# A change to a kernel

A Trainium2 kernel in raw Bass. Each change is traced through the code before it is run; then its result is given, and at the end why.

## The inputs

From the reference program:

~~~python
D_MODEL = 1024
BATCH = 1
SEQ = 512
DEPTH = 1
NORM_EPS = 1e-6
NEG_INF = -1e30
TOP_BONUS = 1e9
NUM_BUCKETS = 32
T5_MAX_DISTANCE = 128
NSA_HEADS = 8
NSA_KV_GROUPS = 2
NSA_HEAD_DIM = 64
CMP_LEN = 32
CMP_STRIDE = 16
SEL_BLOCK = 64
SEL_TOPK = 16
WINDOW = 512
NSA_Q_BLOCK = 128
NSA_WIDTH = NSA_HEADS * NSA_HEAD_DIM
NSA_KV_WIDTH = NSA_KV_GROUPS * NSA_HEAD_DIM
N_NSA_BRANCH = 3
GLA_HEADS = 4
GLA_KEY_DIM = 64
GLA_VAL_DIM = 128
GLA_GATE_RANK = 16
GLA_GATE_TAU = 16.0
GLA_CHUNK = 64
MOBA_HEADS = 8
MOBA_HEAD_DIM = 64
MOBA_BLOCK = 256
MOBA_TOPK = 3
MOBA_Q_BLOCK = 32
MOBA_WIDTH = MOBA_HEADS * MOBA_HEAD_DIM
N_BRANCHES = 3
FFN_HIDDEN = ((8 * D_MODEL + 3 * 256 - 1) // (3 * 256)) * 256
D_IN = sum(SPLIT_SIZES)
kernel_name = 'hybrid_nsa_gla_moba_block'
_drawn_inputs = setup_inputs
def setup_inputs(seed: int = 0) -> dict:
    key = jax.random.key(seed)
    ks = jax.random.split(key, 22)
    L, dk = DEPTH, NSA_HEAD_DIM
    def nrm(k, shape, scale):
        return jax.random.normal(k, shape, jnp.float32) * scale
    return {
        'x': nrm(ks[0], (BATCH, SEQ, D_MODEL), 1.0),
        'rel_bias': nrm(ks[1], (NUM_BUCKETS, NSA_HEADS + MOBA_HEADS), 0.2),
        'norm_mix_pre': 1.0 + nrm(ks[2], (L, D_MODEL), 0.02),
        'norm_mix_post': 1.0 + nrm(ks[3], (L, D_MODEL), 0.02),
        'norm_ffn_pre': 1.0 + nrm(ks[4], (L, D_MODEL), 0.02),
        'norm_ffn_post': 1.0 + nrm(ks[5], (L, D_MODEL), 0.02),
        'w_in': nrm(ks[6], (L, D_MODEL, D_IN), D_MODEL ** -0.5),
        'nsa_pe_k': nrm(ks[7], (L, CMP_LEN, dk), 0.1),
        'nsa_pe_v': nrm(ks[8], (L, CMP_LEN, dk), 0.1),
        'nsa_cmp_k_w1': nrm(ks[9], (L, CMP_LEN * dk, dk), (CMP_LEN * dk) ** -0.5),
        'nsa_cmp_k_w2': nrm(ks[10], (L, dk, dk), dk ** -0.5),
        'nsa_cmp_v_w1': nrm(ks[11], (L, CMP_LEN * dk, dk), (CMP_LEN * dk) ** -0.5),
        'nsa_cmp_v_w2': nrm(ks[12], (L, dk, dk), dk ** -0.5),
        'gla_gate_w2': nrm(ks[13], (L, GLA_GATE_RANK, GLA_HEADS * GLA_KEY_DIM), GLA_GATE_RANK ** -0.5),
        'gla_gate_b': nrm(ks[14], (L, GLA_HEADS * GLA_KEY_DIM), 0.1),
        'gla_norm': 1.0 + nrm(ks[15], (L, GLA_VAL_DIM), 0.02),
        'w_branch_a': nrm(ks[16], (L, NSA_WIDTH, D_MODEL), NSA_WIDTH ** -0.5),
        'w_branch_b': nrm(ks[17], (L, GLA_HEADS * GLA_VAL_DIM, D_MODEL), (GLA_HEADS * GLA_VAL_DIM) ** -0.5),
        'w_branch_c': nrm(ks[18], (L, MOBA_WIDTH, D_MODEL), MOBA_WIDTH ** -0.5),
        'w_out': nrm(ks[19], (L, D_MODEL, D_MODEL), D_MODEL ** -0.5),
        'w_ffn_in': nrm(ks[20], (L, D_MODEL, 2 * FFN_HIDDEN), D_MODEL ** -0.5),
        'w_ffn_out': nrm(ks[21], (L, FFN_HIDDEN, D_MODEL), FFN_HIDDEN ** -0.5),
    }
def setup_inputs(seed=0):
    import zlib
    import numpy as np
    out = dict(_drawn_inputs(seed))
    spreads = {}
    factors = {'norm_mix_post': 3.635,
     'norm_ffn_pre': 3.462,
     'norm_ffn_post': 16.234,
     'nsa_pe_k': 34.768,
     'gla_norm': 3.809,
     'rel_bias': 2.716,
     'nsa_pe_v': 4.48}
    for name, (base, spread) in spreads.items():
        noise = np.random.default_rng([zlib.crc32(name.encode()), seed]).standard_normal(out[name].shape)
        drawn = base * np.exp(spread * noise) if base else spread * noise
        out[name] = jnp.asarray(drawn.astype(out[name].dtype))
    for name, factor in factors.items():
        out[name] = (out[name] * factor).astype(out[name].dtype)
    return out
~~~

## The kernel

This version passes the check below. Parts that the changes do not touch are left out, as marked.

~~~python
from contextlib import ExitStack
import numpy as np
import concourse.bass as bass
from concourse import mybir
F32 = mybir.dt.float32
F32R = mybir.dt.float32r
BF16 = mybir.dt.bfloat16
U16 = mybir.dt.uint16
U8 = mybir.dt.uint8
ALU = mybir.AluOpType
ACT = mybir.ActivationFunctionType
AX = mybir.AxisListType
P = 128
SEQ, D = 512, 1024
NT = SEQ // P
KD = D // P
# ... lines 17 to 20 left out
CHUNK = 1024
RAW_SLOTS, SPLIT_SLOTS = 4, 2
A_Q, A_KC, A_VC, A_KS, A_VS, A_KW, A_VW, A_G = 0, 512, 640, 768, 896, 1024, 1152, 1280
B_Q, B_K, B_V, B_R, B_LR = 1304, 1560, 1816, 2328, 2840
C_Q, C_K, C_V, M_G = 2856, 3368, 3880, 4392
STRAIGHT = ([("agl", 0), ("bq", 0), ("bq", 1), ("bk", 0), ("bk", 1)]
            + [("bv", j) for j in range(4)] + [("br", j) for j in range(4)]
            + [("kc", 0), ("vc", 0), ("w1k", 0), ("w1v", 0), ("ks", 0), ("kw", 0), ("aq", 0), ("aq", 1)]
# ... lines 29 to 35 stand in the diff
WIDTH = {"agl": KD * 64}
FIRST_MOBA = STRAIGHT.index(("cq", 0))
CMP_BACK = FIRST_MOBA + 4
S_GNORM, S_GB, S_W2, S_REL, S_PEK, S_PEV, S_CK2, S_CV2, S_PRE, S_END = 0, 1, 257, 513, 529, 561, 593, 657, 721, 729
D0, D_TABLE = 544, 1056
GELU_1 = 2 * (2 / np.pi) ** 0.5
# ... lines 42 to 47 left out
    for c, (kind, j) in enumerate(STRAIGHT):
        if kind not in ("bv", "br", "nv", "cv"):
# ... lines 50 to 57 left out
NSA_UNITS = [(br, 4 * g + p, i) for p in range(4) for g in range(2) for i in TILE_ORDER for br in ("s", "w")]
MOBA_UNITS = [("m", h, i) for h in range(8) for i in TILE_ORDER]
UNITS = NSA_UNITS + MOBA_UNITS
N_NSA = len(NSA_UNITS)
# ... lines 62 to 67 stand in the diff
        def sem(name):
            return ctx.enter_context(nc.semaphore(name))
        bank = [ctx.enter_context(nc.psum_tensor(f"bank{i}", [P, 512], F32)) for i in range(8)]
        def at(kib, name, shape, dt=F32):
            return nc.alloc_sbuf_tensor_at(name, shape, dt, offset=int(SBUF_BASE + kib * 1024))
        hh = at(0, "h_hi", [P, KD, SEQ], F32R)
        hl = at(16, "h_lo", [P, KD, SEQ], F32R)
        raw = at(32, "w_raw", [P, RAW_SLOTS, CHUNK])
        wh = at(48, "w_hi", [P, SPLIT_SLOTS, CHUNK], F32R)
        wl = at(56, "w_lo", [P, SPLIT_SLOTS, CHUNK], F32R)
# ... lines 78 to 85 left out
        obh = at(72, "ob_hi", [P, 4, SEQ], F32R)
        obl = at(80, "ob_lo", [P, 4, SEQ], F32R)
        band = at(88, "band", [P, 16, 256])
# ... lines 89 to 94 stand in the diff
        relb = at(136.25, "relb", [96, 3, 16], BF16)
        relr = at(136.5, "relr", [96, 2, 16])
        aqh = at(112, "aq_hi", [P, 4, SEQ], F32R)
        aql = at(120, "aq_lo", [P, 4, SEQ], F32R)
        akh = at(128, "ak_hi", [P, 2, SEQ], F32R)
        akl = at(132, "ak_lo", [P, 2, SEQ], F32R)
# ... lines 101 to 132 left out
        meh = at(156, "me_hi", [P, KD, SEQ], F32R)
        mel = at(172, "me_lo", [P, KD, SEQ], F32R)
        sig = at(188, "sig", [P, 2, SEQ])
        mrg = at(192, "mrg", [P, 2, SEQ])
        prod = at(196, "prod", [P, SEQ])
# ... lines 138 to 152 left out
        w_in = [sem(f"w_in{s}") for s in range(RAW_SLOTS)]
        w_hi = sem("w_hi")
        w_lo_pool, w_lo_dve = sem("w_lo_pool"), sem("w_lo_dve")
        w_used = sem("w_used")
# ... lines 157 to 176 left out
        cs_full, cs_sub, cs_exp, cs_prob, cs_tr, cs_T = (sem("cs_full"), sem("cs_sub"), sem("cs_exp"),
                                                         sem("cs_prob"), sem("cs_tr"), sem("cs_T"))
        bias_ready, s_full, s_max, s_exp = sem("bias_ready"), sem("s_full"), sem("s_max"), sem("s_exp")
# ... lines 180 to 185 stand in the diff
        n_hi, n_lo = sem("n_hi"), sem("n_lo")
        f_sig, f_free, a_hi, a_lo = sem("f_sig"), sem("f_free"), sem("a_hi"), sem("a_lo")
        z_full, z_sq, z_ms, z_rstd, out_ready = (sem("z_full"), sem("z_sq"), sem("z_ms"), sem("z_rstd"),
# ... lines 189 to 191 left out
        def landed(eng, slot, turn):
            eng.wait_ge(w_in[slot], 16 * (turn + 1))
        def lo_split(eng, c):
            if c < C_MERGE:
                eng.wait_ge(w_lo_pool, c + 1)
            else:
                eng.wait_ge(w_lo_dve, c + 1 - C_MERGE)
        def single_out(eng, c):
            eng.wait_ge(s_free[SINGLE[c] % 2], SINGLE[c] // 2 + 1)
        def tile_done(eng, c, group, t):
            if t < NT - 1:
                eng.wait_ge(tm_done, 3 * group + t + 1)
            else:
                eng.wait_ge(w_used, c + 1)
        def y_tile_done(eng, t):
            if t < NT - 1:
                eng.wait_ge(y_full, t + 1)
            else:
                eng.wait_ge(w_used, C_OUT + 8)
# ... lines 211 to 219 left out
        def pe_cols(kv):
            at_ = (S_PEK, S_PEV)[kv]
# ... lines 222 to 226 left out
        def slot_of(kind, j=0):
# ... lines 228 to 241 left out
            return 8 + (u - N_NSA) // 4, u % 4 == 0, u % 4 == 3
        def full_bias(eng, n):
            h = bias_head(n)
# ... lines 245 to 251 stand in the diff
            b = 64 * (n % 2)
            return bank[4 + n % 2][b:b + 64, :]
        def head_rows(n):
# ... lines 255 to 259 left out
        def transposed_hi(sa, t):
            for half in range(2):
                sa.wait_ge(n_T, 2 * t + half + 1)
# ... lines 263 to 269 stand in the diff
                    sa.wait_ge(s_max, u + 1)
                    sa.activation(sc[:, u % 8, 0:n], sc[:, u % 8, 0:n], ACT.Exp, bias=ast[:, u % 8, 0:1],
                                  scale=-1.0, accum_out=ast[:, u % 8, 1:2]).then_inc(s_exp, 1)
                v = u - T_LAG
                if 0 <= v < len(UNITS) and v % 2 == 0:
                    n = P * (UNITS[v][2] + 1)
                    sa.wait_ge(t_full, v + 1)
                    if v >= 3:
                        sa.wait_ge(pv_done, v - 2)
                    sa.activation(pT[v % 3][:, 0:n], bank[2][:, 0:n], ACT.Copy).then_inc(t_out[0], 1)
                v = u - PV_LAG - 1
                if 0 <= v < len(UNITS) and head_of(v)[2]:
# ... lines 282 to 287 stand in the diff
                ve.tensor_tensor(hl[:, 4 * half:4 * half + 4, P * t:P * t + P],
                                 bank[4 * half + t][:, :].rearrange("p (k c) -> p k c", k=4),
                                 hh[:, 4 * half:4 * half + 4, P * t:P * t + P].bitcast(F32),
                                 ALU.subtract).then_inc(n_lo, 1)
        def compressed_scores(ve, link):
            for t in range(NT):
                ve.wait_ge(cs_full, t // 2 + 1)
                ins = ve.tensor_tensor(pcs[:, 8 * t:8 * t + 8, :], bank[6 + t // 2][:, 256 * (t % 2):256 * (t % 2) + 256]
                                       .rearrange("p (h n) -> p h n", h=8), cmpb[:, t, :, :], ALU.add)
                link(ins)
            link(ve.tensor_reduce(cst[:, 0, :], pcs[:, :, :], AX.X, ALU.max))
            link(ve.tensor_scalar(cst[:, 0, :], cst[:, 0, :], -1e29, None, ALU.max))
            ve.tensor_tensor(pcs[:, :, :], pcs[:, :, :], cst[:, 0, :].unsqueeze(2).broadcast_to([P, 32, 32]),
                             ALU.subtract).then_inc(cs_sub, 1)
            ve.wait_ge(cs_exp, 1)
            link(ve.tensor_reduce(cst[:, 1, :], pcs[:, :, :], AX.X, ALU.add))
            link(ve.tensor_scalar(cst[:, 1, :], cst[:, 1, :], 1e-20, None, ALU.max))
            link(ve.reciprocal(cst[:, 2, :], cst[:, 1, :]))
            ve.wait_ge(gate_ready, 1)
            link(ve.tensor_tensor(cst[:, 3, :].rearrange("p (t h) -> p t h", t=NT),
                                  cst[:, 2, :].rearrange("p (t h) -> p t h", t=NT),
# ... lines 309 to 315 stand in the diff
                    k, first, _ = head_of(u)
                    ve.wait_ge(s_full, u + 1)
                    if u >= 8:
                        ve.wait_ge(t_full, u - 7)
                    if first:
                        ve.wait_ge(bias_ready, 2 * k + 2)
                    ve.tensor_tensor_reduce(sc[:, u % 8, 0:n], score_bank(u)[:, 0:n], fullb[:, k % 2, 512 - n:512],
                                            -1.0, 3e38, ALU.add, ALU.min, ast[:, u % 8, 0:1]).then_inc(s_max, 1)
                    if first and DVE_BIAS <= k + 1 < 16:
                        ve.wait_ge(s_max, u)
                        full_bias(ve, k + 1)
                v = u - 2
                if 0 <= v < len(UNITS):
                    br, h, i = UNITS[v]
                    ve.wait_ge(s_exp, v + 1)
                    if br == "m":
                        ve.reciprocal(ast[:, v % 8, 2:3], ast[:, v % 8, 1:2]).then_inc(s_rcp, 1)
                    else:
                        g = 3 * h + (1 if br == "s" else 2)
                        link(ve.reciprocal(ast[:, v % 8, 3:4], ast[:, v % 8, 1:2]))
                        ve.tensor_tensor(ast[:, v % 8, 2:3], ast[:, v % 8, 3:4], gate[:, i, g:g + 1],
                                         ALU.mult).then_inc(s_rcp, 1)
                v = u - T_LAG
                if 0 <= v < len(UNITS) and v % 2 == 1:
                    n = P * (UNITS[v][2] + 1)
                    ve.wait_ge(t_full, v + 1)
                    if v >= 3:
                        ve.wait_ge(pv_done, v - 2)
                    ve.tensor_copy(pT[v % 3][:, 0:n], bank[3][:, 0:n]).then_inc(t_out[1], 1)
                    if v == len(UNITS) - 1:
                        ve.wait_ge(t_out[0], len(UNITS) // 2)
                        ve.engine_nop().then_inc(d_free, 2)
                v = u - PV_LAG - 2
                if 0 <= v < len(UNITS) and head_of(v)[2]:
                    n = head_of(v)[0]
# ... lines 351 to 356 stand in the diff
            single_out(te, slot_of("aq", 2))
            for g in range(2):
                r = slice(64 * g, 64 * g + 64)
                for p in range(4):
                    last = three(bank[6 + g][:, :], ckh[r, P * p:P * p + P], ckl[r, P * p:P * p + P], aqh[r, p, :],
# ... lines 362 to 380 left out
        def attention_pe(te, mm, three):
            for t in range(NT):
                te.wait_ge(tm_free[t], 5)
            for u in range(STEPS):
                if u < len(UNITS):
# ... lines 386 to 395 stand in the diff
                if 0 <= v < len(UNITS):
                    te.wait_ge(s_prob, v + 1)
                    if v >= 2:
                        te.wait_ge(t_out[v % 2], v // 2)
                    for j in range(UNITS[v][2] + 1):
# ... lines 401 to 404 left out
                if 0 <= v < len(UNITS):
                    br, h, i = UNITS[v]
                    values = qkv(v)[4]
                    n, first, _ = head_of(v)
# ... lines 409 to 411 left out
                    if first and n >= 2:
                        te.wait_ge(head_lo, n - 1)
# ... lines 414 to 418 left out
                    if br == "w":
                        g, r = h // 4, 32 * (h % 4)
# ... lines 421 to 426 stand in the diff
            for t in range(NT):
                sp.dma_start(xs[:, t, :], x_d[t * P:(t + 1) * P, :]).then_inc(x_in[t], 16)
            def fetch(c):
                if c >= RAW_SLOTS:
# ... lines 431 to 443 stand in the diff
                    sp.wait_ge(w_lo_dve, i * RAW_SLOTS + (c - RAW_SLOTS + 1 - C_MERGE))
                    sp.dma_start(raw[:, c % RAW_SLOTS, :],
                                 wpack[bass.ds(i * RAW_SLOTS + c, 1), :, :].rearrange("o p n -> (o p) n")
                                 ).then_inc(w_in[c % RAW_SLOTS], 16)
            for c in range(first + (N_CHUNKS - first) // RAW_SLOTS * RAW_SLOTS, N_CHUNKS):
                fetch(c)
            sp.dma_start(wfpost[:, :], rows_d[2, :, :]).then_inc(wfpost_in, 16)
            for t in range(NT):
                sp.wait_ge(out_ready, t + 1)
                sp.dma_start(out_d[0, t * P:(t + 1) * P, :], x1[:, t, :]).then_inc(stored, 16)
            sp.wait_ge(stored, 16 * NT)
        @block.gpsimd
        def _(pool):
# ... lines 457 to 471 left out
            def lo(c):
                s, b = c % RAW_SLOTS, c % SPLIT_SLOTS
                n = WIDTH.get(STRAIGHT[c][0], CHUNK)
                landed(pool, s, c // RAW_SLOTS)
                pool.wait_ge(w_hi, c + 1)
                pool.tensor_tensor(wl[:, b, 0:n], raw[:, s, 0:n], wh[:, b, 0:n].bitcast(F32),
                                   ALU.subtract).then_inc(w_lo_pool, 1)
            def scale(u):
# ... lines 480 to 482 left out
                pool.tensor_tensor(sc[:, u % 8, 0:n], sc[:, u % 8, 0:n],
                                   ast[:, u % 8, 2:3].broadcast_to([P, n]), ALU.mult).then_inc(s_prob, 1)
# ... lines 485 to 522 left out
        def _(sa):
            sa.dma_start(onehot[:, :].bitcast(U16), onehot_d[:, :]).then_inc(onehot_in, 16)
            sa.dma_start(lmask[:, :, :], mask_d[:, :, :]).then_inc(mask_in, 16)
            def hi(c):
                s, b = c % RAW_SLOTS, c % SPLIT_SLOTS
                n = WIDTH.get(STRAIGHT[c][0], CHUNK) if c < C_MERGE else CHUNK
                landed(sa, s, c // RAW_SLOTS)
                if c >= SPLIT_SLOTS:
                    sa.wait_ge(w_used, c - SPLIT_SLOTS + 1)
                sa.activation(wh[:, b, 0:n], raw[:, s, 0:n], ACT.Copy).then_inc(w_hi, 1)
# ... lines 533 to 562 left out
            for c in range(C_MERGE):
# ... lines 564 to 601 left out
                elif kind == "cv" and j == 3:
                    for t in range(NT):
                        tile_done(sa, c, 3, t)
                        sa.activation(cv[:, t, :], bank[t][:, :], ACT.Copy).then_inc(tm_free[t], 1)
# ... lines 606 to 613 left out
                if c == 4:
                    for p in range(2):
                        aux_full(sa, f"bT{p}")
                        sa.activation(bT[:, 512 * p:512 * p + 512], aux_bank(f"bT{p}")[:, :],
                                      ACT.Copy).then_inc(aux_free[AUX_AT[f"bT{p}"] % 2], 1)
# ... lines 619 to 627 left out
                if c == 14:
                    for k in range(2):
                        aux_full(sa, f"kd{k}")
                        sa.activation(gz[:, 512 * k:512 * k + 512], aux_bank(f"kd{k}")[:, :],
                                      ACT.Copy).then_inc(aux_free[AUX_AT[f"kd{k}"] % 2], 1)
# ... lines 633 to 638 left out
                if c == 19:
                    for t in range(NT):
                        sa.wait_ge(ot_full, t + 1)
                        sa.activation(obh[:, :, P * t:P * t + P], bank[t][:, :].rearrange("p (h c) -> p h c", h=4),
                                      ACT.Copy, scale=small[:, S_GNORM:S_GNORM + 1]).then_inc(ot_hi, 1)
                    sa.wait_ge(hid_u, 1)
                    sa.activation(ghid[:, 3, :], ghid[:, 2, :], ACT.Exp, scale=-1.0).then_inc(hid_e, 1)
                if c == FIRST_MOBA - 1:
                    for g in range(2):
                        sa.wait_ge(cs_raw, g + 1)
                        sa.activation(csT[:, g, :], bank[6 + g][:, :], ACT.Copy).then_inc(cs_copied, 1)
                if c == FIRST_MOBA + 1:
                    sa.wait_ge(cs_sub, 1)
                    sa.activation(pcs[:, :, :], pcs[:, :, :], ACT.Exp).then_inc(cs_exp, 1)
                if c == CMP_BACK:
                    for k in range(2):
# ... lines 655 to 677 stand in the diff
                y_tile_done(sa, t)
                for half in range(2):
                    if 2 * t + half > 0:
# ... lines 681 to 702 left out
            with sa.Fori(0, NF // 2) as i:
                for f in range(2):
                    for part in range(2):
                        c = C_FIN + 2 * f + 2 + part
                        if part == 1:
                            sa.wait_ge(w_used, i * 4 + C_FIN + 2 * f + 1)
                            sa.wait_ge(f_free, i * 2 + f + 1)
                            sa.activation(silu[:, f, :], bank[2 * f][:, :], ACT.Silu).then_inc(f_sig, 1)
                        sa.wait_ge(w_in[c % RAW_SLOTS], i * 16 + 16 * (c // RAW_SLOTS + 1))
                        sa.wait_ge(w_used, i * 4 + c - SPLIT_SLOTS + 1)
                        sa.activation(wh[:, c % 2, :], raw[:, c % RAW_SLOTS, :], ACT.Copy).then_inc(w_hi, 1)
            def act_hi(k):
                sa.wait_ge(f_free, k + 3)
                if k >= 2:
                    sa.wait_ge(w_used, C_FOUT + k - 1)
                sa.activation(ash[:, k % 2, :], act[:, k, :], ACT.Copy).then_inc(a_hi, 1)
# ... lines 719 to 722 left out
            with sa.Fori(0, 4) as i:
                for k in range(4, 8):
                    c = C_FOUT + k
                    sa.wait_ge(w_used, i * 4 + c - 1)
                    sa.activation(ash[:, k % 2, :], act[:, bass.ds(i * 4 + k, 1), :].rearrange("p o n -> p (o n)"),
                                  ACT.Copy).then_inc(a_hi, 1)
                    sa.wait_ge(w_in[c % RAW_SLOTS], i * 16 + 16 * (c // RAW_SLOTS + 1))
                    sa.activation(wh[:, c % 2, :], raw[:, c % RAW_SLOTS, :], ACT.Copy).then_inc(w_hi, 1)
# ... lines 731 to 741 left out
        def _(ve):
            chain = [0]
            def link(ins):
# ... lines 745 to 771 left out
            def lo(c):
                b = c % SPLIT_SLOTS
                ve.wait_ge(w_hi, c + 1)
                ve.tensor_tensor(wl[:, b, :], raw[:, c % RAW_SLOTS, :], wh[:, b, :].bitcast(F32),
                                 ALU.subtract).then_inc(w_lo_dve, 1)
# ... lines 777 to 812 left out
            for c in range(C_MERGE):
# ... lines 814 to 822 left out
                elif kind in ("kc", "vc"):
# ... lines 824 to 829 left out
                    for odd, g in KX_PARTS:
                        dst, src = kx_part(kxl, ps, kv, odd, g)
                        ins = ve.tensor_tensor(dst, src, kx_part(kxh, ps, kv, odd, g)[0].bitcast(F32), ALU.subtract)
# ... lines 833 to 876 left out
                if 15 <= c < 19:
# ... lines 878 to 895 left out
                    ve.tensor_scalar(stat[:, 16 + 4 * t:20 + 4 * t], stat[:, 64 + 4 * t:68 + 4 * t], 1.0 / 128, EPS,
                                     ALU.mult, ALU.add).then_inc(o_ms, 1)
# ... lines 898 to 900 left out
                    for h in range(4):
                        ins = ve.scalar_tensor_tensor(out=gr[:, t, P * h:P * h + P], in0=ps_o[:, P * h:P * h + P],
# ... lines 903 to 905 left out
                if c == 19:
                    for t in range(NT):
                        ve.wait_ge(ot_hi, t + 1)
                        ve.scalar_tensor_tensor(out=obl[:, :, P * t:P * t + P],
# ... lines 910 to 912 left out
                                                op1=ALU.subtract).then_inc(tm_free[t], 1)
# ... lines 914 to 922 left out
                    ve.tensor_tensor(ghid[:, 5, :], ghid[:, 3, :], ghid[:, 0, :], ALU.mult).then_inc(hid_ready, 1)
                if c == 20:
                    aux_full(ve, "cmp")
                    ps_c = aux_bank("cmp")
                    for g in range(2):
# ... lines 928 to 931 left out
                        link(ve.tensor_copy(hi_, src))
                        link(ve.tensor_tensor(lo_, src, hi_.bitcast(F32), ALU.subtract))
                        for r in range(4):
                            ins = ve.tensor_copy(cvv[32 * r:32 * r + 32, g, :], ps_c[32 * g:32 * g + 32, 64:128])
                            ins.then_inc(cmp_ready, 1)
                if c == FIRST_MOBA:
# ... lines 938 to 969 stand in the diff
                ve.wait_ge(y_sq, 2 * t + 2)
                link(ve.tensor_tensor(stat[:, t:t + 1], stat[:, 48 + 2 * t:49 + 2 * t],
                                      stat[:, 49 + 2 * t:50 + 2 * t], ALU.add))
                ve.tensor_scalar(stat[:, 4 + t:5 + t], stat[:, t:t + 1], 1.0 / D, EPS, ALU.mult,
                                 ALU.add).then_inc(y_ms, 1)
            ve.wait_ge(xr_in, 16)
            ve.wait_ge(posts_in, 32)
            def residual(t):
                ve.wait_ge(y_rstd, t + 1)
                for half in range(2):
                    ins = ve.scalar_tensor_tensor(out=x1[:, t, 512 * half:512 * half + 512],
                                                  in0=bank[4 * (1 - half) + t][:, :], scalar=stat[:, 8 + t:9 + t],
                                                  in1=wpost[:, 512 * half:512 * half + 512], op0=ALU.mult,
                                                  op1=ALU.mult)
                link(ins)
                ve.tensor_tensor(x1[:, t, :], x1[:, t, :], xr[:, t, :], ALU.add).then_inc(x1_ready, 1)
            def x_mean(t):
                ve.wait_ge(x_sq, t + 1)
                ve.tensor_scalar(stat[:, 20 + t:21 + t], stat[:, 28 + t:29 + t], 1.0 / D, EPS, ALU.mult,
                                 ALU.add).then_inc(x_ms, 1)
            def normalised(t):
                ve.wait_ge(x_rstd, t + 1)
                ve.wait_ge(x1_ready, t + 1)
                ve.scalar_tensor_tensor(out=xn[:, t % 2, :], in0=x1[:, t, :], scalar=stat[:, 24 + t:25 + t],
                                        in1=wfpre[:, :], op0=ALU.mult, op1=ALU.mult).then_inc(n_ready, 1)
# ... lines 995 to 1016 left out
            with ve.Fori(0, NF // 2) as i:
                for f in range(2):
                    for part in range(2):
                        c = C_FIN + 2 * f + 2 + part
                        ve.wait_ge(w_hi, i * 4 + c + 1)
                        ve.tensor_tensor(wl[:, c % 2, :], raw[:, c % RAW_SLOTS, :], wh[:, c % 2, :].bitcast(F32),
                                         ALU.subtract).then_inc(w_lo_dve, 1)
                        if part == 0:
                            ve.wait_ge(f_sig, i * 2 + f + 1)
                            ve.wait_ge(w_used, i * 4 + C_FIN + 2 * f + 2)
                            ve.tensor_tensor(act[:, bass.ds(i * 2 + f, 1), :].rearrange("p o n -> p (o n)"),
                                             silu[:, f, :], bank[2 * f + 1][:, :], ALU.mult).then_inc(f_free, 1)
            def act_lo(k):
                ve.wait_ge(a_hi, k + 1)
                ve.tensor_tensor(asl[:, k % 2, :], act[:, k, :], ash[:, k % 2, :].bitcast(F32),
                                 ALU.subtract).then_inc(a_lo, 1)
# ... lines 1033 to 1036 left out
            with ve.Fori(0, 4) as i:
                for k in range(4, 8):
                    c = C_FOUT + k
                    ve.wait_ge(a_hi, i * 4 + k + 1)
                    ve.tensor_tensor(asl[:, k % 2, :], act[:, bass.ds(i * 4 + k, 1), :].rearrange("p o n -> p (o n)"),
                                     ash[:, k % 2, :].bitcast(F32), ALU.subtract).then_inc(a_lo, 1)
                    ve.wait_ge(w_hi, i * 4 + c + 1)
                    ve.tensor_tensor(wl[:, c % 2, :], raw[:, c % RAW_SLOTS, :], wh[:, c % 2, :].bitcast(F32),
                                     ALU.subtract).then_inc(w_lo_dve, 1)
# ... lines 1046 to 1048 left out
            def z_mean(t):
# ... lines 1050 to 1052 left out
                ve.tensor_scalar(stat[:, 36 + t:37 + t], stat[:, t:t + 1], 1.0 / D, EPS, ALU.mult,
                                 ALU.add).then_inc(z_ms, 1)
            ve.wait_ge(wfpost_in, 16)
            z_mean(0)
            for t in range(NT):
                ve.wait_ge(z_rstd, t + 1)
                for half in range(2):
                    link(ve.scalar_tensor_tensor(out=xn[:, t % 2, 512 * half:512 * half + 512],
                                                 in0=bank[4 * half + t][:, :], scalar=stat[:, 40 + t:41 + t],
                                                 in1=wfpost[:, 512 * half:512 * half + 512], op0=ALU.mult,
                                                 op1=ALU.mult))
                if t + 1 < NT:
                    z_mean(t + 1)
                ve.tensor_tensor(x1[:, t, :], x1[:, t, :], xn[:, t % 2, :], ALU.add).then_inc(out_ready, 1)
        @block.tensor
        def _(te):
# ... lines 1069 to 1072 left out
                ins.then_inc(pe_rows, 1)
                te.wait_ge(pe_rows, rows_done[0])
            def three(out, lh, ll, rh, rl, start, stop):
# ... lines 1076 to 1084 stand in the diff
            te.wait_ge(onehot_in, 16)
            te.wait_ge(rel_ready, 4)
            for i in range(10):
# ... lines 1088 to 1114 left out
            def level(l):
                for t in range(NT):
# ... lines 1117 to 1120 left out
                    for h in (0, 2, 1, 3):
# ... lines 1122 to 1124 left out
                        cols = slice(512 * p + P * t, 512 * p + P * t + P)
# ... lines 1126 to 1129 left out
            def token_major(c):
                kind, j = STRAIGHT[c]
                b = c % 2
                nk, width, n_j = (4, 256, 2) if kind == "nv" else (2, 512, 4)
                for t in range(NT):
# ... lines 1135 to 1137 left out
                    for k in range(nk):
                        cols = slice(k * width, k * width + width)
# ... lines 1140 to 1145 left out
            def chunk(c):
# ... lines 1147 to 1161 left out
                elif kind in ("w1k", "w1v"):
                    kv = 0 if kind == "w1k" else 1
                    single_out(te, slot_of("kc" if kv == 0 else "vc"))
                    for k in range(16):
                        cols = slice(k // 8, k // 8 + 66)
# ... lines 1167 to 1172 left out
            for c in range(C_MERGE):
# ... lines 1174 to 1254 left out
                if c == FIRST_MOBA - 1:
                    compressed_scores_pe(te, three)
                if c == FIRST_MOBA:
                    compressed_to_queries(te)
                if c == CMP_BACK:
# ... lines 1260 to 1280 stand in the diff
                te.wait_ge(d_ml, 2 * q + 2)
                te.wait_ge(w_hi, c + 1)
                lo_split(te, c)
                if m == 4:
                    te.wait_ge(d_free, 26)
                for t in range(NT):
                    for k in range(2):
                        kk = 2 * q + k
                        cols = slice(512 * k, 512 * k + 512)
                        last = three(bank[4 * (1 - half) + t][:, :], meh[:, kk, t * P:t * P + P],
                                     mel[:, kk, t * P:t * P + P], wh[:, c % 2, cols], wl[:, c % 2, cols],
# ... lines 1292 to 1294 left out
                last.then_inc(w_used, 1)
# ... lines 1296 to 1303 left out
            with te.Fori(0, NF // 2) as i:
                for f in range(2):
                    te.wait_ge(f_free, i * 2 + f + 1)
                    for part in range(2):
                        c = C_FIN + 2 * f + part
                        te.wait_ge(w_hi, i * 4 + c + 1)
                        te.wait_ge(w_lo_dve, i * 4 + c + 1 - C_MERGE)
                        feature_major(bank[2 * f + part][:, :], c % 2).then_inc(w_used, 1)
            def down(k, t, start, stop):
                b, bw = k % 2, (C_FOUT + k) % 2
                for half in range(2):
                    cols = slice(512 * half, 512 * half + 512)
# ... lines 1316 to 1318 left out
            for k in range(2):
                te.wait_ge(w_hi, C_FOUT + k + 1)
# ... lines 1321 to 1327 left out
                last.then_inc(w_used, 1)
            with te.Fori(0, 4) as i:
                for k in range(2, 6):
                    te.wait_ge(w_hi, i * 4 + C_FOUT + k + 1)
                    te.wait_ge(w_lo_dve, i * 4 + C_FOUT + k + 1 - C_MERGE)
# ... lines 1333 to 1337 left out
            for k in range(18, 20):
# ... lines 1339 to 1344 left out
                last.then_inc(w_used, 1)
            te.wait_ge(w_hi, N_CHUNKS)
# ... lines 1347 to 1356 left out
def distance_onehot():
    d = np.arange(D_TABLE) - D0
    table = np.zeros((97, D_TABLE), np.uint16)
    for k in range(3):
        cols = np.nonzero(d >= 0)[0]
# ... lines 1362 to 1368 left out
def pack_weights(a):
    w, out = a["w_in"][0], []
    packed = np.zeros((N_CHUNKS, P, CHUNK), np.float32)
    def tiles(m):
        k, n = m.shape
        return m.reshape(k // P, P, n).transpose(1, 0, 2).reshape(P, k // P * n)
    cols = {"bq": (B_Q, P), "bk": (B_K, P), "kc": (A_KC, P), "vc": (A_VC, P), "ks": (A_KS, P), "kw": (A_KW, P),
            "cq": (C_Q, P), "ck": (C_K, P), }
    for kind, j in STRAIGHT:
        if kind == "agl":
            gap = np.zeros((D, 16), np.float32)
            out.append(tiles(np.concatenate([w[:, B_LR:B_LR + 16], gap, w[:, A_G:A_G + 24], gap[:, :8]], 1)))
        elif kind in cols:
            at, n = cols[kind]
            out.append(tiles(w[:, at + n * j:at + n * j + n]))
        elif kind == "aq":
            out.append(tiles(np.concatenate([w[:, 64 * j:64 * j + 64], w[:, 64 * (j + 4):64 * (j + 4) + 64]], 1)))
        elif kind in ("bv", "br", "cv"):
            at = {"bv": B_V, "br": B_R, "cv": C_V}[kind]
            out.append(tiles(w[256 * j:256 * j + 256, at:at + 512]))
        elif kind == "nv":
            rows = w[512 * j:512 * j + 512]
            out.append(tiles(np.concatenate([rows[:, A_VS:A_VS + P], rows[:, A_VW:A_VW + P]], 1)))
        else:
# ... lines 1393 to 1404 stand in the diff
    for f in range(NF):
        for side in range(2):
            out.append(tiles(a["w_ffn_in"][0][:, HID * side + P * f:HID * side + P * f + P]))
    for k in range(NF):
        out.append(a["w_ffn_out"][0][P * k:P * k + P])
# ... lines 1410 to 1412 left out
def pack_small(a):
    s = np.zeros((P, S_END), np.float32)
# ... lines 1415 to 1419 left out
    for at, name in ((S_PEK, "nsa_pe_k"), (S_PEV, "nsa_pe_v")):
# ... lines 1421 to 1426 left out
def kernel(**inputs):
# ... lines 1428 to 1430 left out
    rows = np.stack([np.broadcast_to(a[n][0], (P, D)) for n in
# ... lines 1432 to 1436 left out
    args = [nc.dram_tensor(n, v.shape, mybir.dt.from_np(v.dtype), kind="ExternalInput").ap()
            for n, v in arrays.items()]
    args.append(nc.dram_tensor("x_out", (1, SEQ, D), F32, kind="ExternalOutput").ap())
    program(nc, *args)
    return run_bass_kernel_spmd(nc, [arrays], core_ids=[0]).results[0]["x_out"]
~~~

## The check

Each version is built for the chip and then run in the instruction-level simulator with its race detector on. The run must end, and the outputs must be finite and agree with the reference within bounds. A version can fail by a data race, a semaphore race, a deadlock, NaN or inf, wrong values, a read of memory that it has not written, or a refusal by the build. The simulator fills memory that was never written with NaN and refuses most reads of bytes that still belong to an earlier tile. The race detector takes semaphore waits and drains, with what follows from them, as order. Queue order serves between TensorE's matmuls and transposes, except in the row-tile case below; on another engine it does not order a compute instruction's write after an earlier compute instruction's read, whatever the distance. It also counts as data races, when nothing orders them, two engines on one PSUM bank and 32-partition quadrant, reads included; two matmuls from different row tiles of one tiling mode into one bank and quadrant; and two Pool instructions in which different Q7 cores both read or both write the same 16 partitions, the cores being counted from each operand's start partition. A wait on an engine's compute instruction covers its earlier compute instructions. Most reads of SBUF or PSUM bytes last written under another tensor's name are refused, padding included.

## Change 1, to the kernel above

~~~diff
--- before.py
+++ after.py
@@ -29,7 +29,10 @@
             + [("nv", 0), ("nv", 1), ("aq", 2), ("aq", 3)]
             + [("cq", j) for j in range(4)] + [("cv", j) for j in range(4)] + [("ck", j) for j in range(4)])
 C_MERGE = len(STRAIGHT)
-C_OUT = C_MERGE + 8 * 6
+N_GATES = 3 * KD
+C_GATE = C_MERGE
+C_BR = C_GATE + N_GATES
+C_OUT = C_BR + N_GATES // 2
 C_FIN = C_OUT + 8
 C_FOUT = C_FIN + 2 * NF
 N_CHUNKS = C_FOUT + NF
@@ -62,6 +65,8 @@
 T_LAG, PV_LAG = 6, 8
 DVE_BIAS = 9
 STEPS = len(UNITS) + PV_LAG + 2
+UNITS_PER_GATE = len(UNITS) // N_GATES
+assert UNITS_PER_GATE * N_GATES == len(UNITS) and UNITS_PER_GATE == 4
 def program(nc, wpack, small_d, rows_d, onehot_d, mask_d, x_d, out_d):
     ctx = ExitStack()
     with ctx:
@@ -89,6 +94,9 @@
         fullb = at(104, "fullb", [P, 2, 512])
         ghid = at(104, "ghid", [64, 6, P])
         cmpb = at(108, "cmpb", [P, NT, 8, 32])
+        gl_out = at(108, "gl_out", [P, 2, SEQ])
+        gl_in = at(128, "gl_in", [P, 4, SEQ])
+        gate_dram = nc.dram_tensor("gate_logits", (N_GATES, P, SEQ), F32, kind="Internal").ap()
         xs = at(112, "xs", [P, NT, D])
         onehot = at(128, "onehot", [97, D_TABLE], BF16)
         rel3 = at(136, "rel3", [97, 16], BF16)
@@ -180,6 +188,8 @@
         s_rcp, s_prob, t_full, pv_done = sem("s_rcp"), sem("s_prob"), sem("t_full"), sem("pv_done")
         t_out = [sem("t_out_act"), sem("t_out_dve")]
         head_hi, head_lo = sem("head_hi"), sem("head_lo")
+        gl_copied, gl_stored, p_full = sem("gl_copied"), sem("gl_stored"), sem("p_full")
+        gl_read = [sem(f"gl_read{i}") for i in range(4)]
         d_sig, d_free, d_acc, d_mh, d_ml = sem("d_sig"), sem("d_free"), sem("d_acc"), sem("d_mh"), sem("d_ml")
         y_full, y_sq, y_ms, y_rstd, x1_ready = sem("y_full"), sem("y_sq"), sem("y_ms"), sem("y_rstd"), sem("x1_ready")
         x_sq, x_ms, x_rstd, n_ready, n_T = sem("x_sq"), sem("x_ms"), sem("x_rstd"), sem("n_ready"), sem("n_T")
@@ -245,7 +255,9 @@
             eng.tensor_copy(fullb[:, n % 2, 0:256], band[:, h, 0:1].broadcast_to([P, 256])).then_inc(bias_ready, 1)
             eng.tensor_copy(fullb[:, n % 2, 256:512], band[:, h, :]).then_inc(bias_ready, 1)
         def score_bank(u):
-            return bank[(0, 1, 6, 7)[u % 4]]
+            return bank[u % 2]
+        def gate_bank(f):
+            return bank[6 + f % 2]
         def bias_head(n):
             return UNITS[8 * n][1] if n < 8 else n
         def output_bank(n):
@@ -263,7 +275,7 @@
                 sa.activation(hh[:, 4 * half:4 * half + 4, P * t:P * t + P],
                               bank[4 * half + t][:, :].rearrange("p (k c) -> p k c", k=4),
                               ACT.Copy).then_inc(n_hi, 1)
-        def attention_act(sa):
+        def attention_act(sa, hi):
             for u in range(STEPS):
                 if u < len(UNITS):
                     n = P * (UNITS[u][2] + 1)
@@ -282,6 +294,13 @@
                     n = head_of(v)[0]
                     sa.wait_ge(pv_done, v + 1)
                     sa.activation(head_rows(n)[0], output_bank(n), ACT.Copy).then_inc(head_hi, 1)
+                if u % 4 == 1 and 0 <= u // 4 - 1 < N_GATES:
+                    f = u // 4 - 1
+                    sa.wait_ge(w_used, C_GATE + f + 1)
+                    if f >= 2:
+                        sa.wait_ge(gl_stored, 16 * (f - 1))
+                    sa.activation(gl_out[:, f % 2, :], gate_bank(f)[:, :], ACT.Copy).then_inc(gl_copied, 1)
+                    hi(C_GATE + f + 2)
         def transposed_lo(ve, t):
             for half in range(2):
                 ve.wait_ge(n_hi, 2 * t + half + 1)
@@ -309,7 +328,7 @@
                                   gate[:, :, :].rearrange("p t (h b) -> p t h b", b=3)[:, :, :, 0], ALU.mult))
             ve.tensor_tensor(pcs[:, :, :], pcs[:, :, :], cst[:, 3, :].unsqueeze(2).broadcast_to([P, 32, 32]),
                              ALU.mult).then_inc(cs_prob, 1)
-        def attention_dve(ve, link):
+        def attention_dve(ve, link, lo):
             for u in range(STEPS):
                 if u < len(UNITS):
                     n = P * (UNITS[u][2] + 1)
@@ -351,6 +370,8 @@
                     hi_, lo_ = head_rows(n)
                     ve.wait_ge(head_hi, n + 1)
                     ve.tensor_tensor(lo_, output_bank(n), hi_.bitcast(F32), ALU.subtract).then_inc(head_lo, 1)
+                if u % 4 == 2 and 0 <= u // 4 - 1 < N_GATES:
+                    lo(C_GATE + u // 4 + 1)
         def compressed_scores_pe(te, three):
             te.wait_ge(cmp_ready, 8)
             single_out(te, slot_of("aq", 3))
@@ -386,10 +407,8 @@
                     br, h, i = UNITS[u]
                     qh, ql, kh, kl, _ = qkv(u)
                     n, cols = P * (i + 1), slice(P * i, P * i + P)
-                    if u == 2:
-                        te.wait_ge(cs_T, 2)
-                    if u >= 4:
-                        te.wait_ge(s_max, u - 3)
+                    if u >= 2:
+                        te.wait_ge(s_max, u - 1)
                     three(score_bank(u)[:, 0:n], qh[:, cols], ql[:, cols], kh[:, 0:n], kl[:, 0:n], True,
                           True).then_inc(s_full, 1)
                 v = u - T_LAG
@@ -421,6 +440,21 @@
                         last = mm(out, cvv[r:r + 32, g, :], pcT[r:r + 32, i, g * P:g * P + P], start=False, stop=True,
                                   skip_group_check=True)
                     last.then_inc(pv_done, 1)
+                if u < len(UNITS):
+                    f, r = divmod(u, UNITS_PER_GATE)
+                    c = C_GATE + f
+                    if r == 0:
+                        te.wait_ge(w_hi, c + 1)
+                        lo_split(te, c)
+                        if f == 0:
+                            te.wait_ge(cs_T, 2)
+                        if f >= 2:
+                            te.wait_ge(gl_copied, f - 1)
+                    for k in (2 * r, 2 * r + 1):
+                        last = three(gate_bank(f)[:, :], wh[:, c % 2, k * P:k * P + P], wl[:, c % 2, k * P:k * P + P],
+                                     hh[:, k, :], hl[:, k, :], k == 0, k == KD - 1)
+                    if r == UNITS_PER_GATE - 1:
+                        last.then_inc(w_used, 1)
         @block.sync
         def _(sp):
             sp.dma_start(small[:, :], small_d[:, :]).then_inc(small_in, 16)
@@ -431,13 +465,33 @@
                     sp.wait_ge(w_hi, c - RAW_SLOTS + 1)
                     lo_split(sp, c - RAW_SLOTS)
                 sp.dma_start(raw[:, c % RAW_SLOTS, :], wpack[c, :, :]).then_inc(w_in[c % RAW_SLOTS], 16)
-            first = C_MERGE + 2 * RAW_SLOTS
-            for c in range(first):
+            def load_logits(f):
+                if f >= 4:
+                    sp.wait_ge(d_sig, f - 3)
+                sp.dma_start(gl_in[:, f % 4, :], gate_dram[f, :, :]).then_inc(gl_read[f % 4], 16)
+            for c in range(C_GATE + RAW_SLOTS):
                 fetch(c)
+            for f in range(N_GATES):
+                fetch(C_GATE + f + RAW_SLOTS)
+                sp.wait_ge(gl_copied, f + 1)
+                sp.dma_start(gate_dram[f, :, :], gl_out[:, f % 2, :]).then_inc(gl_stored, 16)
+            first = C_BR + RAW_SLOTS
+            sp.wait_ge(gl_stored, 16 * N_GATES)
             sp.wait_ge(s_max, len(UNITS))
+            for f in range(4):
+                load_logits(f)
             sp.dma_start(xr[:, :, :], x_d.rearrange("(t p) d -> p t d", p=P)).then_inc(xr_in, 16)
             sp.dma_start(wpost[:, :], rows_d[0, :, :]).then_inc(posts_in, 16)
             sp.dma_start(wfpre[:, :], rows_d[1, :, :]).then_inc(posts_in, 16)
+            for j in range(N_GATES // 2):
+                if first + j < C_OUT:
+                    fetch(first + j)
+                elif first + j < C_OUT + RAW_SLOTS:
+                    fetch(first + j)
+                for f in (2 * j + 4, 2 * j + 5):
+                    if f < N_GATES:
+                        load_logits(f)
+            first = C_OUT + RAW_SLOTS
             with sp.Fori(0, (N_CHUNKS - first) // RAW_SLOTS) as i:
                 for j in range(RAW_SLOTS):
                     c = first + j
@@ -655,23 +709,19 @@
                         sa.wait_ge(cs_tr, k + 1)
                         sa.activation(pcT[:, 2 * k:2 * k + 2, :].rearrange("p a b -> p (a b)"), bank[6 + k][:, :],
                                       ACT.Copy).then_inc(cs_T, 1)
-            attention_act(sa)
-            with sa.Fori(0, 4) as i:
-                for s in range(6):
-                    for part in range(2):
-                        c = C_MERGE + 2 * s + 2 + part
-                        n = CHUNK if part == 0 or s == 5 else CHUNK // 2
-                        if part == 1:
-                            sa.wait_ge(w_used, i * 12 + C_MERGE + 2 * s + 1)
-                            sa.wait_ge(d_free, i * 6 + s + 1)
-                            sa.activation(sig[:, s % 2, :], bank[s % 2][:, :], ACT.Sigmoid).then_inc(d_sig, 1)
-                        sa.wait_ge(w_in[c % RAW_SLOTS], i * 48 + 16 * (c // RAW_SLOTS + 1))
-                        sa.wait_ge(w_used, i * 12 + c - SPLIT_SLOTS + 1)
-                        sa.activation(wh[:, c % 2, 0:n], raw[:, c % RAW_SLOTS, 0:n], ACT.Copy).then_inc(w_hi, 1)
-                    if s % 3 == 2:
-                        sa.wait_ge(d_acc, i * 4 + 2 * (s // 3) + 2)
-                        sa.activation(meh[:, bass.ds(i * 2 + s // 3, 1), :].rearrange("p o n -> p (o n)"),
-                                      mrg[:, s // 3, :], ACT.Copy).then_inc(d_mh, 1)
+            attention_act(sa, hi)
+            for s in range(N_GATES):
+                n, b = divmod(s, 3)
+                sa.wait_ge(gl_read[s % 4], 16 * (s // 4 + 1))
+                if s >= 2:
+                    sa.wait_ge(d_free, s + 1)
+                sa.activation(sig[:, s % 2, :], gl_in[:, s % 4, :], ACT.Sigmoid).then_inc(d_sig, 1)
+                if s % 2 == 0 and s > 0:
+                    hi(C_BR + s // 2 + 1)
+                if b == 2:
+                    sa.wait_ge(d_acc, 2 * n + 2)
+                    sa.activation(meh[:, n, :], mrg[:, n % 2, :], ACT.Copy).then_inc(d_mh, 1)
+            hi(C_OUT + 1)
             for m in range(7):
                 hi(C_OUT + m + 2)
             def y_squares(t):
@@ -938,32 +988,28 @@
                     compressed_scores(ve, link)
                 if c + 2 >= C_MERGE:
                     lo(c + 2)
-            attention_dve(ve, link)
-            with ve.Fori(0, 4) as i:
-                for s in range(6):
-                    for part in range(2):
-                        c = C_MERGE + 2 * s + 2 + part
-                        n = CHUNK if part == 0 or s == 5 else CHUNK // 2
-                        ve.wait_ge(w_hi, i * 12 + c + 1)
-                        ve.tensor_tensor(wl[:, c % 2, 0:n], raw[:, c % RAW_SLOTS, 0:n],
-                                         wh[:, c % 2, 0:n].bitcast(F32), ALU.subtract).then_inc(w_lo_dve, 1)
-                        if part == 0:
-                            ve.wait_ge(d_sig, i * 6 + s + 1)
-                            ve.wait_ge(w_used, i * 12 + C_MERGE + 2 * s + 2)
-                            m, b = mrg[:, s // 3, :], s % 3
-                            ve.tensor_tensor(m if b == 0 else prod[:, :], sig[:, s % 2, :], bank[2 + s % 2][:, :],
-                                             ALU.mult).then_inc(d_free, 1)
-                            if b > 0:
-                                ve.wait_ge(d_free, i * 6 + s + 3)
-                                if b == 2:
-                                    ve.wait_ge(d_acc, i * 4 + 2 * (s // 3) + 1)
-                                ve.tensor_tensor(m, m, prod[:, :], ALU.add).then_inc(d_acc, 1)
-                    if s % 3 == 2:
-                        ve.wait_ge(d_mh, i * 2 + s // 3 + 1)
-                        me_n = bass.ds(i * 2 + s // 3, 1)
-                        ve.tensor_tensor(mel[:, me_n, :].rearrange("p o n -> p (o n)"), mrg[:, s // 3, :],
-                                         meh[:, me_n, :].rearrange("p o n -> p (o n)").bitcast(F32),
-                                         ALU.subtract).then_inc(d_ml, 1)
+            attention_dve(ve, link, lo)
+            for s in range(N_GATES):
+                n, b = divmod(s, 3)
+                m = mrg[:, n % 2, :]
+                if s % 2 == 0 and s > 0:
+                    lo(C_BR + s // 2 + 1)
+                ve.wait_ge(d_sig, s + 1)
+                if s % 2 == 0:
+                    ve.wait_ge(p_full, s // 2 + 1)
+                else:
+                    ve.wait_ge(w_used, C_BR + s // 2 + 1)
+                ve.tensor_tensor(m if b == 0 else prod[:, :], sig[:, s % 2, :], bank[s % 4][:, :],
+                                 ALU.mult).then_inc(d_free, 1)
+                if b > 0:
+                    ve.wait_ge(d_free, s + 3)
+                    if b == 2:
+                        ve.wait_ge(d_acc, 2 * n + 1)
+                    ve.tensor_tensor(m, m, prod[:, :], ALU.add).then_inc(d_acc, 1)
+                if b == 2:
+                    ve.wait_ge(d_mh, n + 1)
+                    ve.tensor_tensor(mel[:, n, :], m, meh[:, n, :].bitcast(F32), ALU.subtract).then_inc(d_ml, 1)
+            lo(C_OUT + 1)
             for m in range(7):
                 lo(C_OUT + m + 2)
             def y_mean(t):
@@ -1076,9 +1122,10 @@
                 mm(out, ll, rh, start=start, stop=False, skip_group_check=True)
                 mm(out, lh, rl, start=False, stop=False, skip_group_check=True)
                 return mm(out, lh, rh, start=False, stop=stop, skip_group_check=True)
-            def feature_major(out, b, k0=0, nk=KD, xh=hh, xl=hl):
+            def feature_major(out, b, nk=KD, xh=hh, xl=hl, at_=0):
                 for k in range(nk):
-                    last = three(out, wh[:, b, k * P:k * P + P], wl[:, b, k * P:k * P + P], xh[:, k, :], xl[:, k, :],
+                    cols = slice(at_ + k * P, at_ + k * P + P)
+                    last = three(out, wh[:, b, cols], wl[:, b, cols], xh[:, k, :], xl[:, k, :],
                                  k == 0, k == nk - 1)
                 return last
             te.wait_ge(small_in, 16)
@@ -1260,21 +1307,19 @@
                     compressed_transposes(te)
             attention_pe(te, mm, three)
             branch = [(oah, oal), (obh, obl), (och, ocl)]
-            with te.Fori(0, 4) as i:
-                for s in range(6):
-                    c = C_MERGE + 2 * s
-                    te.wait_ge(d_free, i * 6 + s + 1)
-                    te.wait_ge(w_hi, i * 12 + c + 1)
-                    te.wait_ge(w_lo_dve, i * 12 + c + 1 - C_MERGE)
-                    feature_major(bank[s % 2][:, :], c % 2).then_inc(w_used, 1)
-                    te.wait_ge(w_hi, i * 12 + c + 2)
-                    te.wait_ge(w_lo_dve, i * 12 + c + 2 - C_MERGE)
-                    xh, xl = branch[s % 3]
-                    if s % 3 == 0:
-                        te.wait_ge(head_lo, 8)
-                    if s % 3 == 2:
-                        te.wait_ge(head_lo, 16)
-                    feature_major(bank[2 + s % 2][:, :], (c + 1) % 2, nk=4, xh=xh, xl=xl).then_inc(w_used, 1)
+            for s in range(N_GATES):
+                c, part = C_BR + s // 2, s % 2
+                if part == 0:
+                    te.wait_ge(w_hi, c + 1)
+                    lo_split(te, c)
+                te.wait_ge(d_free, 2 if s < 4 else s - 1)
+                xh, xl = branch[s % 3]
+                if s == 0:
+                    te.wait_ge(head_lo, 8)
+                if s == 2:
+                    te.wait_ge(head_lo, 16)
+                feature_major(bank[s % 4][:, :], c % 2, nk=4, xh=xh, xl=xl,
+                              at_=512 * part).then_inc(p_full if part == 0 else w_used, 1)
             for m in range(8):
                 c = C_OUT + m
                 half, q = m // 4, m % 4
@@ -1393,12 +1438,17 @@
             m = a["nsa_cmp_k_w1" if kind == "w1k" else "nsa_cmp_v_w1"][0]
             out.append(tiles(m))
     for n in range(KD):
+        for b in range(3):
+            out.append(tiles(w[:, M_G + D * b + P * n:M_G + D * b + P * n + P]))
+    products = []
+    for n in range(KD):
         for b, name in enumerate(("w_branch_a", "w_branch_b", "w_branch_c")):
-            out.append(tiles(w[:, M_G + D * b + P * n:M_G + D * b + P * n + P]))
             rows = a[name][0][:, P * n:P * n + P]
             if b == 0:
                 rows = rows.reshape(2, 4, 64, P).transpose(1, 0, 2, 3).reshape(512, P)
-            out.append(tiles(rows))
+            products.append(tiles(rows))
+    for j in range(len(products) // 2):
+        out.append(np.concatenate(products[2 * j:2 * j + 2], 1))
     for half in range(2):
         for q in range(4):
             out.append(tiles(a["w_out"][0][256 * q:256 * q + 256, 512 * half:512 * half + 512]))
~~~

### Trace

1. Hunks in order.
- Constants: `N_GATES` is 24, `C_BR = C_GATE + 24`, `C_OUT = C_BR + 12` (was C_MERGE + 48).
- `UNITS_PER_GATE`: units 64 + 32 = 96, 96/24 = 4.
- Memory: `gl_out` at 108 KiB, `gl_in` at 128 KiB, internal DRAM `gate_logits`.
- Semaphores: `gl_copied`, `gl_stored`, `p_full`, `gl_read[4]`.
- Banks: scores in `bank[u % 2]`, gates in `bank[6 + f % 2]`.
- ACT attention: logit copy plus `hi`. DVE attention: `lo`.
- PE attention: score wait on `s_max`, two gate k-steps per unit.
- SP: `load_logits`, the stores, new fetch order.
- ACT, DVE and PE merges unrolled over 24 steps; `feature_major` takes `at_`.
- `pack_weights`: gates first, products in pairs.

2. Packing and counts. There are 24 gate tiles [128,1024], and products [128,512] joined in pairs give 12 chunks of 1024. The w_used count is one per gate and one per odd product (even ones go to `p_full`): 24 + 12 = 36 = C_OUT − C_MERGE. 36 and the old 48 are both 0 mod 4, so slots and parities downstream stay. `at_=512 * part` picks the right half.

3. Score banks. PE at u ≥ 2 waits `s_max, u - 1`, so unit u−2, the bank's last reader, is done. At u=2: s_max 1, unit 0. At u=95: s_max 94, unit 93. Sound.

4. Gate banks. f=0 waits `cs_T, 2`, after ACT has copied banks 6 and 7 out. f=2 waits `gl_copied, 1`, the copy of f=0; f=23 waits 22, the copy of f=21. Each accumulation group has its bank to itself while other matmuls interleave, so no other start clears its bits.

5. Could the split pipeline deadlock? ACT at u=5 copies gate 0 after w_used C_GATE+1 (PE finishes it at u=3), then does hi(C_GATE+2). DVE at u=6 does the lo; PE needs it at u=8. Last trips: ACT u=97, f=23, hi(C_BR+1); DVE u=98; STEPS is 106. SP iteration f fetches C_GATE+f+4, needing only the lo of C_GATE+f, then stores f. hi(C_GATE+f+2) needs a fetch from iteration f−2. In the merge, s=2 gives hi(C_BR+2), s=22 gives hi(C_BR+12)=C_OUT, then C_OUT+1. Fetches in the j loop end at C_OUT+3, and the Fori starts at C_OUT+4. No cycle appears.

6. `gl_out` bytes. They overlay `cmpb` (4 KiB each). DVE's last `cmpb` read precedes cs_sub, hence cs_T, gate 0 and the copy. Ordered.

7. Slot reuse of `gl_out`. ACT before copy f: `sa.wait_ge(gl_stored, 16 * (f - 1))`. SP: `sp.wait_ge(gl_copied, f + 1)`, then the store with `.then_inc(gl_stored, 16)`.
At f=2, ACT wants 16, meaning store 0 has finished reading slot 0. Copy 1 has no gl_stored wait, so gl_copied reaches 2 and SP may issue store 1 while store 0 is in flight. Between the two stores SP runs only `fetch(C_GATE + 5)`, whose waits are on w_hi and the lo semaphores, and the gl_copied wait. None covers store 0's completion.
Thus both stores may be pending on one semaphore when ACT waits for 16. The Trainium skill's DMA page says completion is not FIFO per issuing engine, and that two in-flight DMAs sharing a semaphore can let an intermediate threshold pass early. Store 1's increments can meet this wait.

8. Middle trip f=12: the wait is 176, eleven stores. Stores 10 and 11 may both be pending, so 176 can again be made with increments of store 11. Last, f=23: wait 352 with stores 21 and 22 pending. Only SP's `16 * N_GATES` asks for every increment; that one is unambiguous. `gl_read` is split per slot, and its next load waits on d_sig, so it has no such overlap. The finding stands: a wait that different increments can meet, with the WAR on `gl_out` slot 0 left unordered as its consequence.

9. `gl_in` overlays `akh` and `akl`, whose last matmul reads precede s_max 96; SP waits on that. Reads of `gate_dram` follow the full gl_stored count. The places of xr, wpost and wfpre are in left-out lines, so an overlap with `gl_in` cannot be judged.

10. `sig` s=0 no longer waits d_free. ACT has already waited pv_done for the last unit, so PE's attention is finished. Product banks: s<4 waits d_free 2, from the DVE nop after the last T copies; s=4 waits 3, product 0. `sig` reuse at s=2 waits d_free 3, product 0. w_out's m=4 waits 26 = 2 + 24. Banks 6 and 7 at m=0 are covered by d_ml through d_mh on ACT.

11. `prod` on DVE. Is its reuse ordered? At s=1 the add reads `prod` and increments d_acc. At s=2 the product writes `prod`, and only afterwards comes `ve.wait_ge(d_acc, 2 * n + 1)`. The waits before that write are:
- w_hi C_BR+3 in the lo, with hi after w_used C_BR+1;
- d_sig 3, where ACT waited d_free 3, product 0;
- p_full 2, where PE waited d_free 2 and a lo made before the merge.
None follows the add of s=1. In the old loop the part-1 `lo` came after the add, and PE's wait on that lo led to the w_used wait before the next product; that path went with the block. Queue order on DVE does not order a write after a read in this check, so this is a second fault, a data race at s = 2, 5, 8 and so on.

12. `mrg` reuse: product n+2 follows d_mh n+1, which follows d_acc increments later than the mel read of n. That closes.

13. Weighing. Two ordering faults appear on every run. The gl_stored wait is reached at u=13 in attention, for f=2; the prod write only after all attention. The earlier is a shared DMA semaphore met by increments of either store, a semaphore race. The prod race is the second candidate, should the detector treat one queue's DMA increments as ordered. No hang or wrong packing was found. The forecast is a semaphore race on gl_stored.

Verdict before the run: it fails with a semaphore race (chance of passing: 4 in 100).

### Result

The version failed with a semaphore race.

~~~text
SemaphoreRace: Activation (I-1354) waits for semaphore $182 gl_stored >= 16, which can be met by SP (I-257) (incremented it to 16) and also by SP (I-262) (incremented it to 32): on hardware the wait may pass after either.
~~~

## Trying a fix

Step 7 found it: Activation's gl_stored >= 16 at f=2 can be met by store 0 (I-257, to 16) or store 1 (I-262, to 32). SP must await earlier stores before each new one, which needs no new semaphore. Step 11's prod race is mended too.

~~~diff
--- before.py
+++ after.py
@@ -475,4 +475,6 @@
                 fetch(C_GATE + f + RAW_SLOTS)
                 sp.wait_ge(gl_copied, f + 1)
+                if f > 0:
+                    sp.wait_ge(gl_stored, 16 * f)
                 sp.dma_start(gate_dram[f, :, :], gl_out[:, f % 2, :]).then_inc(gl_stored, 16)
             first = C_BR + RAW_SLOTS
@@ -1000,10 +1002,10 @@
                 else:
                     ve.wait_ge(w_used, C_BR + s // 2 + 1)
+                if b == 2:
+                    ve.wait_ge(d_acc, 2 * n + 1)
                 ve.tensor_tensor(m if b == 0 else prod[:, :], sig[:, s % 2, :], bank[s % 4][:, :],
                                  ALU.mult).then_inc(d_free, 1)
                 if b > 0:
                     ve.wait_ge(d_free, s + 3)
-                    if b == 2:
-                        ve.wait_ge(d_acc, 2 * n + 1)
                     ve.tensor_tensor(m, m, prod[:, :], ALU.add).then_inc(d_acc, 1)
                 if b == 2:
~~~

Store f is now issued only after all 16 * f earlier increments, so an increment that ACT's wait does not count comes after those it counts. The wait on d_acc moves in front of the write of prod and still orders the later add. Neither wait closes a cycle, and no semaphore is added. The remaining risk is an overlap of gl_in with tensors placed in left-out lines, such as xr, wpost or wfpre. Chance of passing: 76 in 100.

The patched version passed the check.

The run confirms that the race on `gl_stored` is gone; the patched version was not run on a chip. It cures the fault with more order than needed: two logit stores no longer overlap, and the next `fetch` waits behind the earlier store. "SP must await earlier stores" is false as a necessity: one semaphore per `gl_out` slot would also do. The moved `d_acc` wait was not tested alone, so it is not proven needed.

## Why change 1 failed

The deciding rule is on the Trainium skill's DMA page: up to 16 engines each add their share, and two DMAs in flight on one semaphore can pass a threshold before the first has finished. Between two such DMAs, an uncounted increment is safe only if it is ordered after the wait or after the counted increments.

Before the change there were no logit stores, and the gates were read from PSUM.

A chip could be harmed: Activation could overwrite slot 0 while some engines still read it, sending wrong logits to `gate_dram` (not run).

The trace in hindsight. The forecast was right. Step 7 decided it, and the thresholds recount: 16 at f = 2, 176 at f = 12, 352 at f = 23.

Step 12 is false in "product n+2 follows d_mh n+1, which follows d_acc increments later than the mel read of n": `d_mh` n+1 follows only the adds of tiles up to n, before that `mel` read. The product is ordered by waits inside tile n+1, such as those on `d_free` and `d_acc` and the one on `d_mh` at value n+2, so the step's conclusion holds.

Step 11's second fault, the `prod` write at s = 2 with no wait on the add of s = 1, was shown by no run. The patched version lacks it, since `ve.wait_ge(d_acc, 2 * n + 1)` now precedes the product. Step 9's doubt on `xr` and the weights rested on left-out lines; the check found no fault there in the patched version.

To carry over. When two DMAs, loads or stores, add to one semaphore, check whether the later one can be issued before the earlier one completes. If so, a wait that counts only the earlier one's increments is ambiguous, while a wait for the full count of both is not. Give each in-flight slot its own semaphore, or let the issuer wait for the earlier DMA first, at the cost of the overlap.
